# A change to a kernel

A Trainium2 kernel in raw Bass. Each change is traced through the code before it is run; then its result is given, and at the end why.

## The inputs

From the reference program:

~~~python
D_MODEL = 1024
BATCH = 1
SEQ = 128
DEPTH = 2
DEC_BATCH = 1
DEC_SEQ = 512
PAST_LEN = 256
GRID_W = 64
NORM_EPS = 1e-6
ATTN_HEADS = 8
ATTN_KV_HEADS = 2
HEAD_DIM = 64
ATTN_WIDTH = ATTN_HEADS * HEAD_DIM
KV_WIDTH = ATTN_KV_HEADS * HEAD_DIM
Q_BLOCK = 128
ROPE_THETA = 10000.0
ROPE_AXIS_DIM = HEAD_DIM // 2
RET_HEADS = 4
RET_DK = 64
RET_DV = 64
RET_QK_WIDTH = RET_HEADS * RET_DK
RET_WIDTH = RET_HEADS * RET_DV
RET_CHUNK = 128
RET_DECAY_EXP_FWD = 5.0
RET_DECAY_EXP_BWD = 5.5
FOURIER_GROUPS = 4
FOURIER_DIM = 64
FOURIER_WIDTH = FOURIER_GROUPS * FOURIER_DIM
MIX_WIDTH = ATTN_WIDTH + RET_WIDTH + FOURIER_WIDTH
IN_SPLITS = (ATTN_WIDTH, KV_WIDTH, KV_WIDTH, RET_QK_WIDTH, RET_QK_WIDTH, RET_WIDTH, RET_WIDTH, RET_WIDTH, FOURIER_WIDTH)
IN_WIDTH = 2304
D_FF = 2816
N_MOD = 6
kernel_name = "hybrid_diffusion_retention_fourier_gqa_step"
_drawn_inputs = setup_inputs
def setup_inputs(seed: int = 0) -> dict:
    key = jax.random.key(seed)
    ks = jax.random.split(key, 22)
    nrm = jax.random.normal
    f32 = jnp.float32
    d = D_MODEL
    return {
        'x_prompt': nrm(ks[0], (BATCH, SEQ, d), f32),
        'x_sample': nrm(ks[1], (DEC_BATCH, DEC_SEQ, d), f32),
        'c': nrm(ks[2], (DEC_BATCH, d), f32),
        'cache_attn_k': nrm(ks[3], (DEC_BATCH, DEPTH, PAST_LEN, ATTN_KV_HEADS, HEAD_DIM), f32),
        'cache_attn_v': nrm(ks[4], (DEC_BATCH, DEPTH, PAST_LEN, ATTN_KV_HEADS, HEAD_DIM), f32),
        'state_ret': 0.5 * nrm(ks[5], (DEC_BATCH, DEPTH, 2, RET_HEADS, RET_DK, RET_DV), f32),
        'c_ctx': nrm(ks[6], (d,), f32),
        'w_mod': 0.5 * d ** -0.5 * nrm(ks[7], (DEPTH, d, N_MOD * d), f32),
        'b_mod': 0.02 * nrm(ks[8], (DEPTH, N_MOD * d), f32),
        'norm1_w': 1.0 + 0.02 * nrm(ks[9], (DEPTH, d), f32),
        'w_in': d ** -0.5 * nrm(ks[10], (DEPTH, d, IN_WIDTH), f32),
        'q_norm_w': 1.0 + 0.02 * nrm(ks[11], (DEPTH, HEAD_DIM), f32),
        'k_norm_w': 1.0 + 0.02 * nrm(ks[12], (DEPTH, HEAD_DIM), f32),
        'w_out': MIX_WIDTH ** -0.5 * nrm(ks[13], (DEPTH, MIX_WIDTH, d), f32),
        'norm2_w': 1.0 + 0.02 * nrm(ks[14], (DEPTH, d), f32),
        'w_up': d ** -0.5 * nrm(ks[15], (DEPTH, d, 2 * D_FF), f32),
        'conv_w': 3.0 ** -0.5 * nrm(ks[16], (DEPTH, 3, 2 * D_FF), f32),
        'conv_b': 0.02 * nrm(ks[17], (DEPTH, 2 * D_FF), f32),
        'w_down': D_FF ** -0.5 * nrm(ks[18], (DEPTH, D_FF, d), f32),
        'final_norm_w': 1.0 + 0.02 * nrm(ks[19], (d,), f32),
    }
def setup_inputs(seed=0):
    import zlib
    import numpy as np
    out = dict(_drawn_inputs(seed))
    spreads = {}
    factors = {'cache_attn_k': 6.05,
     'cache_attn_v': 4.835,
     'q_norm_w': 8.0,
     'k_norm_w': 3.088,
     'norm2_w': 6.409,
     'conv_b': 6.97,
     'final_norm_w': 2.83}
    for name, (base, spread) in spreads.items():
        noise = np.random.default_rng([zlib.crc32(name.encode()), seed]).standard_normal(out[name].shape)
        drawn = base * np.exp(spread * noise) if base else spread * noise
        out[name] = __import__('jax').numpy.asarray(drawn.astype(out[name].dtype))
    for name, factor in factors.items():
        out[name] = (out[name] * factor).astype(out[name].dtype)
    return out
~~~

## The kernel

This version passes the check below. Parts that the changes do not touch are left out, as marked.

~~~python
from contextlib import ExitStack
import concourse.bass as bass
from concourse import mybir
F32 = mybir.dt.float32
F32R = mybir.dt.float32r
ALU = mybir.AluOpType
ACT = mybir.ActivationFunctionType
AX = mybir.AxisListType
P = 128
D = 1024
KD = D // P
CTX = 128
LAT = 512
TOK = CTX + LAT
NT = TOK // P
TH = TOK // 2
DEPTH = 2
HEADS = 8
HD = 64
# ... lines 20 to 26 left out
CHUNKS = (8, 8, 6)
IN_COLS = (0, 256, 512, 768, 1024, 1280, 2048, 1536, 1792)
U_Q0, U_Q1, U_KV, U_RQ, U_RK, U_RV, U_FX, U_GF, U_GB, U_DFTC, U_COS, U_SIN = range(12)
U_OUT = 12
U_UP = (16, 28, 40)
# ... lines 32 to 39 stand in the diff
                      ("c64l", 128), ("s64l", 128), ("c64c", 128), ("s64c", 128),
                      ("cos", 512), ("sin", 512), ("maskf", 512), ("maskb", 512),
                      ("qdf", 256), ("qdb", 256), ("kdf", 256), ("kdb", 256), ("gam", 4)):
# ... lines 43 to 55 stand in the diff
             "u0", "u1", "ty0f", "by0f", "ty0b", "by0b", "ty1f", "by1f", "ty1b", "by1b")
NC, ND = len(C_USE), len(D_USE)
RS_USE = uses("n1", "q0", "q1", "q2", "q3", "k", "r0f", "r0b", "r1f", "r1b", "n2")
NRS = len(RS_USE)
def program(nc, x_prompt, x_sample, c, cache_k, cache_v, state_ret, c_ctx, w_mod, b_mod, norm1_w, w_in,
# ... lines 61 to 66 left out
    w_mod_v = w_mod.rearrange("l (k p) n -> l p k n", p=P)
    with ExitStack() as ctx:
        def sb(name, shape, dt=F32, stack=None):
            return (stack or ctx).enter_context(nc.sbuf_tensor(name, shape, dt))
# ... lines 71 to 76 stand in the diff
        w_hi = sb("w_hi", [P, 2, 2048], F32R)
# ... lines 78 to 85 stand in the diff
        bmod_l = sb("bmod_l", [P, 48])
        n2_l = sb("n2_l", [P, KD])
# ... lines 88 to 98 left out
        alias = ExitStack()
        tn = sb("tn", [P, 2, TOK], F32, alias)
        hf = sb("hf", [P, 2, TOK], F32, alias)
# ... lines 102 to 107 stand in the diff
        phase = ExitStack()
        kT = sb("kT", [P, TOK], F32, phase)
# ... lines 110 to 113 left out
        rk = sb("rk", [P, NT, 256], F32, ret)
# ... lines 115 to 121 stand in the diff
        sqq = sb("sqq", [P, TOK], F32, tmp)
        rtmp = sb("rtmp", [P, LAT], F32, tmp)
        tmp.close()
        tmp = ExitStack()
        k2 = sb("k2", [P, KEYS], F32, tmp)
        k2_hi = sb("k2_hi", [P, KEYS], F32R, tmp)
        k_past = sb("k_past", [P, 2, P], F32, tmp)
# ... lines 129 to 135 stand in the diff
        a_dec = sb("a_dec", [P, 2, TOK], F32, ret)
# ... lines 137 to 162 left out
        gf = sb("gf", [P, TOK], F32, ffn)
# ... lines 164 to 170 stand in the diff
        y_t = sb("y_t", [P, 2, TOK], F32, ends)
        ends.close()
        psum = ctx.enter_context(nc.psum_tensor("psum", [P, 8, 512], F32))
# ... lines 174 to 201 stand in the diff
        c_done = sem("c_done")
        c_free = sem("c_free")
# ... lines 204 to 208 left out
        tn_ok = sem("tn_ok")
        hf_ok = sem("hf_ok")
        h_hi_ok = sem("h_hi_ok")
        h_ok = sem("h_ok")
# ... lines 213 to 271 left out
        class Chain:
            def __init__(self, e, s):
                self.e, self.s, self.n = e, s, 0
            def link(self, ins):
                ins.then_inc(self.s, 1)
                self.n += 1
                self.e.wait_ge(self.s, self.n)
            def clear(self):
                self.e.sem_clear(self.s)
# ... lines 281 to 290 stand in the diff
            for half_ in range(2):
                sp.dma_start(prm_rows[R_QN:R_KN, half_ * HD:(half_ + 1) * HD], q_norm_w).then_inc(loads, 16)
                sp.dma_start(prm_rows[R_KN:R_END, half_ * HD:(half_ + 1) * HD], k_norm_w).then_inc(loads, 16)
            sp.dma_start(bmod_rows[:, :], flat(b_mod, 2)).then_inc(loads, 16)
            for l in range(DEPTH):
                sp.dma_start(conv_rows[:, l, 0:3, :], conv_w[l].rearrange("t (r n) -> r t n", n=P)).then_inc(loads, 16)
# ... lines 297 to 306 stand in the diff
                    for dst, src in srcs(h):
                        ins = sp.dma_start(dst, src)
# ... lines 309 to 311 left out
            def square_unit(w, L, col, k=8):
                def srcs(h):
                    n = min(4, k - 4 * h) // 2
# ... lines 315 to 323 stand in the diff
                        weights(L, u, square_unit(lambda l, ks, c0: w_in_v[l, :, ks, c0:c0 + 256], L, IN_COLS[u]))
# ... lines 325 to 327 left out
                    else:
                        weights(L, u, lambda h: [(w_stage[:, h, 512 * b:512 * b + 512],
# ... lines 330 to 335 stand in the diff
                sp.dma_start(k_past[:, :, :], cache_k[0, L].rearrange("(t p) g d -> p t (g d)", p=P)).then_inc(kv_in, 16)
                sp.dma_start(v_all[:, 10:14, :], cache_v[0, L].rearrange("(t p) g d -> p t (g d)", p=P)).then_inc(kv_in, 16)
                for e in range(2):
                    sp.dma_start(ret_s0[HD * e:HD * e + HD, :, :, :].rearrange("p r t v -> p (r t) v"),
                                 state_ret[0, L].rearrange("r (t e) d v -> e d (r t) v", e=2)[e]).then_inc(s0_in, 16)
                unit_in(1)
# ... lines 342 to 348 stand in the diff
                        weights(L, U_OUT + 2 * i + s,
                                square_unit(lambda l, ks, c0: w_out_v[l, :, ks, bass.ds(c0, 256)], L, 512 * i + 256 * s))
                first = 0
                for n, up, down in zip(CHUNKS, U_UP, U_DOWN):
                    with sp.Fori(0, n // 2) as i:
                        for s in range(2):
                            col = 256 * i + P * (first + s)
                            for h in range(2):
                                sp.wait_ge(w_split, JOBS * L + 4 * i + 2 * (up + s) + h + 1)
                                v = w_up_v.rearrange("l p k (g n) -> l p k g n", g=2)
                                sp.dma_start(w_stage[:, h, :].rearrange("p (k g n) -> p k g n", k=4, g=2)[:, :, 0, :],
                                             v[L, :, 4 * h:4 * h + 4, 0, bass.ds(col, P)]).then_inc(w_landed[h], 16)
                                sp.dma_start(w_stage[:, h, :].rearrange("p (k g n) -> p k g n", k=4, g=2)[:, :, 1, :],
                                             v[L, :, 4 * h:4 * h + 4, 1, bass.ds(col, P)]).then_inc(w_landed[h], 16)
# ... lines 363 to 376 left out
            sp.dma_start(y_sample[0].rearrange("(t p) n -> p t n", p=P), rows[:, 1:NT, :]).then_inc(stored, 16)
            sp.wait_ge(stored, 16 * 6)
        @block.tensor
        def _(pe):
            def mm(out, lhs, rhs, start=True, stop=True):
                return pe.matmul(out, lhs, rhs, start=start, stop=stop, skip_group_check=True)
            def take(place, L, name):
                s, order, n = (c_free, C_USE, NC) if place == "C" else (d_free, D_USE, ND)
                pe.wait_ge(s, n * L + order[name] + 1)
            def give(place, ins):
                ins.then_inc(c_done if place == "C" else d_done, 1)
            pe.sem_inc(one, 1)
            pe.sem_inc(a_free, 1)
            pe.sem_inc(b_free, 1)
            pe.sem_inc(c_free, 1)
# ... lines 392 to 398 stand in the diff
            pe.sem_inc(pt_ok, 2)
            pe.sem_inc(pv_done, 4)
            pe.sem_inc(o_ok, 2)
            pe.sem_inc(g_ok, 1)
            pe.sem_inc(s_done, 8)
            pe.sem_inc(t_done, 12)
            pe.sem_inc(cv_ok, 2)
            pe.sem_inc(gf_ok, 1)
            pe.sem_inc(sg_ok, 1)
            pe.wait_ge(loads, 16 * 15)
# ... lines 409 to 413 left out
            for k in range(KD):
                if k >= 2:
                    pe.wait_ge(xt_free, k - 1)
# ... lines 417 to 433 stand in the diff
                for t in range(NT):
                    ins = mm(PC[:, 768 + t:769 + t], sq_acc[:, P * t:P * t + P], cst("ones"))
                give("C", ins)
# ... lines 437 to 443 left out
            def spread_heads(L, place, name, rs):
                pe.wait_ge(rs_ok, NRS * L + RS_USE[rs] + 1)
                for t in range(NT):
                    for e in range(2):
                        dst = PC if place == "C" else PD
# ... lines 449 to 470 left out
            def token_job(u, tiles, cols, par):
                a, b = cols
                n = b - a
                for i, t in enumerate(tiles):
                    for k in range(KD):
                        m = 0
                        for w, y in ((w_hi, act_hi), (w_hi, act_lo), (w_lo, act_hi)):
                            ins = mm(pair[par][:, n * i:n * i + n], y[:, k, P * t:P * t + P],
                                     w[:, u % 2, 256 * k + a:256 * k + b], k == 0 and m == 0, k == KD - 1 and m == 2)
# ... lines 480 to 491 stand in the diff
                    take("D", L, f"st{t}")
                    for i in range(NT):
                        ins = mm(PD[:, 2 * i:2 * i + 2], sqq[:, P * i:P * i + P], cst("blk"))
                    give("D", ins)
                def rotate(t):
                    pe.wait_ge(q_copied if t < 4 else k_normed, (4 * L + t if t < 4 else L) + 1)
                    take("D", L, f"rot{t}")
                    src = qT[:, t, CTX:TOK] if t < 4 else kT[:, CTX:TOK]
                    give("D", mm(PD[:, 0:LAT], cst("rot"), src))
                def tile(u, t, last=8):
                    arrive_slot[0] = u % 2
                    def arrive(k):
                        if u == 0 and t == 0:
                            pe.wait_ge(h_ok, 16 * L + k + 1)
# ... lines 506 to 508 left out
                for u in range(9):
                    for t in range(2):
# ... lines 511 to 518 left out
                            tile(u, t)
# ... lines 520 to 525 stand in the diff
                            rotate(j - 2)
                        if j == 6:
                            take("C", L, "kbc")
# ... lines 529 to 608 left out
                def variances(t):
                    for r, w in enumerate("fb"):
                        pe.wait_ge(osq_ok, 4 * L + 2 * t + r + 1)
                        take("D", L, f"ty{t}{w}")
                        for n in range(NT):
                            ins = mm(PD[:, 2 * n:2 * n + 2], o_sq[:, r, P * n:P * n + P], cst("blk"))
                        give("D", ins)
                        take("D", L, f"by{t}{w}")
# ... lines 617 to 623 stand in the diff
                within(0, 0)
# ... lines 625 to 655 left out
                with pe.Fori(0, 2) as i:
                    def scores(q, b):
# ... lines 658 to 662 left out
                        dst = pair[2 + b % 2]
# ... lines 664 to 713 left out
                                feature_job(L, u, square_cols(t), t, k, (act_hi, act_lo) if act is None else (g_hi, g_lo), arrive)
# ... lines 715 to 721 stand in the diff
                            arrive_slot[0] = u % 2
                            for t in range(2):
                                pe.wait_ge(a_free if t == 0 else b_free, UNITS * L + 2 * i + u + 1)
                                def arrive(k, u=u, t=t, s=s):
                                    if first == 0 and s == 0 and t == 0:
                                        pe.wait_ge(h_ok, 16 * L + 8 + k + 1)
# ... lines 728 to 734 stand in the diff
            for t in range(NT):
                ins = mm(PC[:, 768 + t:769 + t], sq_acc[:, P * t:P * t + P], cst("ones"))
            ins.then_inc(c_done, 1)
            pe.wait_ge(rs_ok, NRS * DEPTH + 1)
            for t in range(NT):
                ins = mm(PC[:, P * t:P * t + P], rstd[:, t:t + 1].to_broadcast([P, P]), ident)
            ins.then_inc(c_done, 1)
# ... lines 742 to 749 left out
        def _(act):
# ... lines 751 to 761 left out
            def split_first(L):
                for h in range(2):
                    act.wait_ge(w_landed[h], 32 * UNITS * L + 32)
                    act.activation(w_hi[:, 0, 1024 * h:1024 * h + 1024], w_stage[:, h, :], ACT.Copy).then_inc(w_hi_ok, 1)
            def squares(L, m, at):
                act.wait_ge(x_new, 2 * KD * L + at + m + 1)
                act.wait_ge(sq_used, 2 * KD * L + at + m - 1)
                return act.activation
            def norm(L, first, at):
                for k in range(KD):
                    act.wait_ge(tn_ok, 2 * KD * L + at + k + 1)
                    if k >= 2:
                        act.wait_ge(h_ok, 2 * KD * L + at + k - 1)
                    sc = scale1 if first == 0 else scale2
                    act.activation(hf[:, k % 2, 0:CTX], tn[:, k % 2, 0:CTX], ACT.Identity,
                                   bias=mod[:, first + k, 0:1], scale=sc[:, k, 0:1])
                    chain.link(act.activation(hf[:, k % 2, CTX:TOK], tn[:, k % 2, CTX:TOK], ACT.Identity,
# ... lines 779 to 791 stand in the diff
                norm(L, 0, 0)
                for u in range(9):
                    split(L, u + 1, width=CTX if u + 1 == U_DFTC else 1024)
                    for t in range(2):
# ... lines 796 to 798 left out
                        if j <= 4:
                            dst, w = (qT[:, j, :], 0) if j < 4 else (kT[:, :], 1)
                            copied = act.activation(dst.rearrange("p (h n) -> p h n", h=2), halves(t), ACT.Identity,
                                                    bias=0.0, scale=qk_w[:, w:w + 1])
# ... lines 803 to 813 left out
                        elif u == U_RQ:
                            act.activation(rqT[:, t, :].rearrange("p (h n) -> p h n", h=2), halves(t),
                                           ACT.Copy).then_inc(free, 1)
                        elif u == U_RK:
                            dst = rk[:, 0:4, :] if t == 0 else rk[:, 4:5, :]
# ... lines 819 to 821 left out
                            act.sem_inc(tok_ok, 1)
                            act.sem_inc(free, 1)
                        elif u == U_FX:
                            dst = fx_hi[:, 0:4, :] if t == 0 else fx_hi[:, 4:5, :]
                            n = 1024 if t == 0 else 256
                            act.activation(dst.rearrange("p b n -> p (b n)"), pair[t][:, 0:n],
                                           ACT.Copy).then_inc(fx_hi_ok, 1)
# ... lines 829 to 834 stand in the diff
                    for t in range(2):
# ... lines 836 to 842 left out
                        act.sem_inc(y_ok, 1)
                        act.sem_inc(free, 1)
                for t in range(2):
                    act.wait_ge(c_done, NC * L + C_USE[f"four{t}"] + 1)
                    act.activation(act_hi[:, 6 + t, CTX:TOK], PC[:, 0:LAT], ACT.Copy)
                    act.activation(act_hi[:, 6 + t, 0:CTX], PC[:, LAT:TOK], ACT.Copy).then_inc(four_hi, 1)
# ... lines 849 to 874 left out
                with act.Fori(0, 2) as i:
# ... lines 876 to 884 left out
                    def exps(q):
                        act.wait_ge(t_done, 48 * L + 24 * i + 6 * q + 6)
                        for b in range(4):
                            act.wait_ge(nb_ok, 32 * L + 16 * i + 4 * q + b + 1)
                            at = 4 * (q % 2) + b
# ... lines 890 to 906 left out
                def square_units(first, at, last=False):
                    def two(i, more):
                        for s in range(2):
                            if not (last and isinstance(i, int) and i == 1 and s == 1):
                                split(L, first + s + 1 + (2 * i if isinstance(i, int) else 0), None if isinstance(i, int) else i)
                            if at is not None:
                                for t in range(2):
                                    m = 4 * i + 2 * s + t
                                    act.wait_ge(x_new, 2 * KD * L + at + m + 1)
                                    act.wait_ge(sq_used, 2 * KD * L + at + m - 1)
# ... lines 917 to 920 left out
                    else:
                        with act.Fori(0, 2) as i:
                            two(i, None)
                square_units(U_OUT, KD)
# ... lines 925 to 931 stand in the diff
                            split(L, up + s + 1, i)
                            for t in range(2):
                                act.wait_ge(job_done, JOBS * L + 2 * (up + s) + t + 3 + 4 * i)
# ... lines 935 to 939 left out
                                act.sem_inc(u_ok, 1)
                                act.sem_inc(a_free if t == 0 else b_free, 1)
# ... lines 942 to 944 left out
                            act.wait_ge(gf_ok, NJ * L + 2 * i + first + s + 2)
# ... lines 946 to 951 stand in the diff
            def tell(ins, *sems):
                chain.link(ins)
                for s in sems:
                    dve.sem_inc(s, 1)
# ... lines 956 to 961 left out
            def add_squares(L, m, slot, at):
                dve.wait_ge(sq_ok, 2 * KD * L + at + m + 1)
                tell(dve.tensor_tensor(sq_acc[:, :], sq_acc[:, :], sq[:, slot, :], ALU.add), sq_used)
            def norm(L, which, at):
# ... lines 966 to 969 left out
                dve.wait_ge(c_done, NC * L + C_USE["bc" + which] + 1)
                for k in range(KD + 1):
                    if k < KD:
                        if k >= 2:
                            dve.wait_ge(h_hi_ok, 2 * KD * L + at + k - 1)
# ... lines 975 to 979 left out
                    if k >= 1:
# ... lines 981 to 986 stand in the diff
            dve.memset(sq_acc[:, :], 0.0)
            for k in range(KD):
                dve.wait_ge(xt_ps, k + 1)
                tell(dve.tensor_copy(x[:, k, :], pair[k % 2][:, 0:TOK]), xt_free, x_new)
                if k >= 1:
                    dve.wait_ge(sq_ok, k)
# ... lines 993 to 1009 stand in the diff
                dve.tensor_copy(qk_w[:, 0:1], prm[:, bass.ds(L + R_QN, 1)])
                dve.tensor_copy(qk_w[:, 1:2], prm[:, bass.ds(L + R_KN, 1)])
# ... lines 1012 to 1018 left out
                    chain.link(dve.tensor_tensor(src, src, cst("cos"), ALU.mult))
                    tell(dve.tensor_tensor(rtmp[:, :], PD[:, 0:LAT], cst("sin"), ALU.mult), d_free)
                    chain.link(dve.tensor_tensor(src, src, rtmp[:, :], ALU.add))
                def powers(t):
# ... lines 1023 to 1025 left out
                    tell(dve.tensor_scalar(vsum[:, 0:2 * NT], PD[:, 0:2 * NT], k, k * EPS, ALU.mult, ALU.add), v_ok, d_free)
                for u in range(9):
# ... lines 1028 to 1035 stand in the diff
                            dve.wait_ge(c_done, NC * L + C_USE["kbc"] + 1)
                            tell(dve.tensor_tensor(kT[:, :], kT[:, :], PC[:, 0:TOK], ALU.mult), c_free, k_normed)
                        if j == 8:
# ... lines 1039 to 1045 left out
                            for g in range(2):
                                rows_ = slice(HD * g, HD * g + HD)
                                for half_ in range(2):
                                    to = slice(HD * half_, HD * half_ + HD)
# ... lines 1050 to 1055 left out
                            dve.sem_inc(kp_ok, 1)
                        if u == U_RV:
                            dve.wait_ge(job_done, JOBS * L + j + 3)
                            dst, n = (rv[:, 0:4, :], 1024) if t == 0 else (rv[:, 4:5, :], 256)
                            tell(dve.tensor_copy(dst.rearrange("p b n -> p (b n)"), pair[t][:, 0:n]), rv_ok,
                                 a_free if t == 0 else b_free)
                            dve.wait_ge(c_done, NC * L + C_USE[f"rkt{t}"] + 1)
                            dve.tensor_copy(rkT[:, t, :], PC[:, 0:TOK]).then_inc(c_free, 1)
                        if u == U_FX:
                            dve.wait_ge(fx_hi_ok, 2 * L + t + 1)
                            dst, src, n = (fx_lo[:, 0:4, :], fx_hi[:, 0:4, :], 1024) if t == 0 else (fx_lo[:, 4:5, :], fx_hi[:, 4:5, :], 256)
# ... lines 1067 to 1074 stand in the diff
                for t in range(2):
                    dve.wait_ge(four_hi, 2 * L + t + 1)
                    dve.tensor_tensor(act_lo[:, 6 + t, CTX:TOK], PC[:, 0:LAT], act_hi[:, 6 + t, CTX:TOK].bitcast(F32), ALU.subtract)
                    dve.tensor_tensor(act_lo[:, 6 + t, 0:CTX], PC[:, LAT:TOK], act_hi[:, 6 + t, 0:CTX].bitcast(F32),
                                      ALU.subtract).then_inc(c_free, 1)
# ... lines 1080 to 1104 left out
                def states(t):
# ... lines 1106 to 1114 left out
                    for n in range(3):
                        for r, to, frm, up in ((0, n + 1, n, n + 1), (1, 2 - n, 3 - n, 3 - n)):
                            for e in range(2):
                                rows_ = slice(HD * e, HD * e + HD)
                                at = 512 * r + P * up + HD * e
# ... lines 1120 to 1169 left out
                with dve.Fori(0, 2) as i:
# ... lines 1171 to 1175 left out
                    def maximum(q, b):
                        dve.wait_ge(s_done, 32 * L + 16 * i + 4 * q + b + 9)
                        at = 4 * (q % 2) + b
# ... lines 1179 to 1243 left out
                    chain.clear()
# ... lines 1245 to 1251 stand in the diff
                            split(L, up + s + 1, i)
# ... lines 1253 to 1272 left out
                    chain.clear()
# ... lines 1274 to 1279 stand in the diff
            dve.wait_ge(c_done, NC * DEPTH + 2)
# ... lines 1281 to 1291 left out
        def _(pool):
            pool.memset(half[:, :], -0.5).then_inc(pool_chain, 1)
            pool.wait_ge(pool_chain, 1)
            with pool.Fori(0, DEPTH) as L:
                for name, n in RS_USE.items():
                    pool.wait_ge(v_ok, NRS * L + n + 1)
                    w = NT if name in ("n1", "n2") else 2 * NT
                    if name[0] == "q":
                        dst = q_rs[:, int(name[1]), :, :].rearrange("p t e -> p (t e)")
# ... lines 1301 to 1306 stand in the diff
    f32 = np.float32
    out = np.zeros((P, NCONST), np.float64)
# ... lines 1309 to 1356 left out
def kernel(**inputs):
# ... lines 1358 to 1363 left out
    const, dft = constants(_np)
# ... lines 1365 to 1373 left out
~~~

## The check

Each version is built for the chip and then run in the instruction-level simulator with its race detector on. The run must end, and the outputs must be finite and agree with the reference within bounds. A version can fail by a data race, a semaphore race, a deadlock, NaN or inf, wrong values, a read of memory that it has not written, or a refusal by the build. The simulator fills memory that was never written with NaN and refuses most reads of bytes that still belong to an earlier tile.

## Change 1, to the kernel above

~~~diff
--- before.py
+++ after.py
@@ -32,8 +32,9 @@
 U_DOWN = (24, 36, 46)
 UNITS = 50
 JOBS = 2 * UNITS
-MOD_PRE = 16
-MOD_REST = 32
+MOD_ROUNDS = 4
+MT = KD * MOD_ROUNDS
+V_SH1, V_SC1, V_G1, V_SH2, V_SC2, V_G2 = range(6)
 CONST = {}
 _at = 0
 for _name, _width in (("ident", 128), ("ones", 1), ("blk", 2), ("center", 128), ("rot", 128),
@@ -43,13 +44,14 @@
     CONST[_name] = (_at, _at + _width)
     _at += _width
 NCONST = _at
+CONST_A = CONST["cos"][0]
 R_CC, R_C, R_N1, R_N2, R_FIN, R_QN, R_KN, R_END = 0, 8, 16, 32, 48, 56, 58, 60
 C_BMOD = R_END
 C_CONV = C_BMOD + 96
 NPRM = C_CONV + DEPTH * 4 * 44
 def uses(*names):
     return {n: i for i, n in enumerate(names)}
-C_USE = uses("sum1", "bc1", "kbc", "rkt0", "rkt1", "four0", "four1",
+C_USE = uses("sum1", "bc1", "mod0", "kbc", "mod1", "rkt0", "rkt1", "mod2", "mod3", "four0", "four1",
              "at00", "at01", "cen0f", "cen0b", "at10", "at11", "cen1f", "cen1b",
              "sctx", "sum2", "bc2")
 D_USE = uses("st0", "st1", "rot0", "st2", "rot1", "st3", "rot2", "st4", "rot3", "rot4", "kct", "kcache",
@@ -71,6 +73,9 @@
         def sem(name):
             return ctx.enter_context(nc.semaphore(name))
         x = sb("x", [P, KD, TOK])
+        alias = ExitStack()
+        m_pre_a = sb("m_pre_a", [P, 10, D], F32, alias)
+        alias.close()
         act_hi = sb("act_hi", [P, KD, TOK], F32R)
         act_lo = sb("act_lo", [P, KD, TOK], F32R)
         w_stage = sb("w_stage", [P, 2, 1024])
@@ -78,8 +83,9 @@
         w_lo = sb("w_lo", [P, 2, 2048], F32R)
         const = sb("const", [P, NCONST])
         prm = sb("prm", [P, NPRM])
-        silu_c = sb("silu_c", [P, KD, 2])
-        mod_pre = sb("mod_pre", [P, DEPTH, MOD_PRE, 2])
+        silu_c = sb("silu_c", [P, KD, 32])
+        mod_rows = sb("mod_rows", [P, 256])
+        mod_next = sb("mod_next", [P, 2 * KD, 2])
         mod = sb("mod", [P, 48, 2])
         scale1 = sb("scale1", [P, KD, 2])
         scale2 = sb("scale2", [P, KD, 2])
@@ -102,6 +108,9 @@
         sq = sb("sq", [P, 2, TOK], F32, alias)
         sq_acc = sb("sq_acc", [P, TOK], F32, alias)
         alias.close()
+        alias = ExitStack()
+        m_next = sb("m_next", [P, KD // 2, D], F32, alias)
+        alias.close()
         qT = sb("qT", [P, 4, TOK])
         v_all = sb("v_all", [P, 14, HD])
         kp = sb("kp", [P, 2, KEYS], F32R)
@@ -115,7 +124,7 @@
         rv = sb("rv", [P, NT, 256], F32, ret)
         gate = sb("gate", [P, 2, 2, TOK], F32, ret)
         proj = ExitStack()
-        m_stage = sb("m_stage", [P, 2, KD, P], F32, proj)
+        m_stage = sb("m_stage", [P, 2, D], F32, proj)
         fx_hi = sb("fx_hi", [P, NT, 256], F32R, proj)
         fx_lo = sb("fx_lo", [P, NT, 256], F32R, proj)
         tmp = ExitStack()
@@ -129,7 +138,7 @@
         tmp.close()
         tmp = ExitStack()
         dft_y = sb("dft_y", [P, 2, 2, LAT], F32, tmp)
-        dft_yc = sb("dft_yc", [P, 2, 2, CTX], F32, tmp)
+        dft_yc = m_stage[:, 0, 0:4 * CTX].rearrange("p (t w n) -> p t w n", t=2, w=2)
         tmp.close()
         proj.close()
         k_dec = sb("k_dec", [P, 2, NT, P], F32, ret)
@@ -164,7 +173,7 @@
         ffn.close()
         ends = ExitStack()
         rows = sb("rows", [P, NT, D], F32, ends)
-        m_pre = sb("m_pre", [P, 2, KD, 256], F32, ends)
+        m_pre_b = sb("m_pre_b", [P, 6, D], F32, ends)
         prm_rows = sb("prm_rows", [R_END, P], F32, ends)
         bmod_rows = sb("bmod_rows", [96, P], F32, ends)
         conv_rows = sb("conv_rows", [44, DEPTH, 4, P], F32, ends)
@@ -174,28 +183,37 @@
         pair = [psum[:, 2 * i:2 * i + 2, :].rearrange("p b n -> p (b n)") for i in range(4)]
         PA, PB_, PC, PD = pair
         probs_c = probs[:, 0, :, :].rearrange("p b n -> p (b n)")
-        mod_ps = psum[:, 7, 0:64].rearrange("p (t s) -> p t s", s=2)
+        mod_ps = psum[:, 7, 0:256]
+        mod_tp = PC[:, 768:1024]
+        def m_pre(n):
+            return m_pre_a[:, n, :] if n < 10 else m_pre_b[:, n - 10, :]
         def cst(name, lo=0, hi=None):
             a, b = CONST[name]
             return const[:, a + lo:(b if hi is None else a + hi)]
         ident = cst("ident")
         one = sem("one")
         loads = sem("loads")
+        const_in = sem("const_in")
         row_in = sem("row_in")
-        pre_in = [sem(f"pre_in{i}") for i in range(2)]
-        pre_used = sem("pre_used")
+        pre_in = [sem(f"pre_in{i}") for i in range(4)]
+        next_in = sem("next_in")
+        next_sums = sem("next_sums")
+        next_used = sem("next_used")
+        next_rows = sem("next_rows")
+        next_turned = sem("next_turned")
+        next_ok = sem("next_ok")
         prm_t = sem("prm_t")
         prm_ok = sem("prm_ok")
         silu_ok = sem("silu_ok")
         xt_ps = sem("xt_ps")
         xt_free = sem("xt_free")
-        pre_ps = sem("pre_ps")
         w_landed = [sem(f"w_landed{i}") for i in range(2)]
         w_hi_ok = sem("w_hi_ok")
         w_split = sem("w_split")
         m_landed = [sem(f"m_landed{i}") for i in range(2)]
         m_used = sem("m_used")
-        mod_ok = sem("mod_ok")
+        m_sums = sem("m_sums")
+        m_rows_ok = sem("m_rows_ok")
         job_done = sem("job_done")
         a_free = sem("a_free")
         b_free = sem("b_free")
@@ -281,10 +299,10 @@
                 self.n = 0
         @block.sync
         def _(sp):
-            sp.dma_start(const[:, :], const_d).then_inc(loads, 16)
             flat = lambda a, r: a.rearrange("(r n) -> r n", n=P) if r == 1 else a.rearrange("l (r n) -> (l r) n", n=P)
             sp.dma_start(prm_rows[R_CC:R_C, :], flat(c_ctx, 1)).then_inc(loads, 16)
             sp.dma_start(prm_rows[R_C:R_N1, :], flat(c, 2)).then_inc(loads, 16)
+            sp.dma_start(const[:, 0:CONST_A], const_d[:, 0:CONST_A]).then_inc(loads, 16)
             sp.dma_start(prm_rows[R_N1:R_N2, :], flat(norm1_w, 2)).then_inc(loads, 16)
             sp.dma_start(prm_rows[R_N2:R_FIN, :], flat(norm2_w, 2)).then_inc(loads, 16)
             sp.dma_start(prm_rows[R_FIN:R_QN, :], flat(final_norm_w, 1)).then_inc(loads, 16)
@@ -297,10 +315,9 @@
                 sp.dma_start(conv_rows[:, l, 3, :], conv_b[l].rearrange("(r n) -> r n", n=P)).then_inc(loads, 16)
             sp.dma_start(rows[:, 0, :], x_prompt[0]).then_inc(row_in, 16)
             sp.dma_start(rows[:, 1:NT, :], x_sample[0].rearrange("(t p) n -> p t n", p=P)).then_inc(row_in, 16)
-            with sp.Fori(0, DEPTH) as L:
-                for n in range(8):
-                    sp.wait_ge(pre_used, 8 * L + n + 1)
-                    sp.dma_start(m_pre[:, n % 2, :, :], w_mod_v[L, :, :, 256 * n:256 * n + 256]).then_inc(pre_in[n % 2], 16)
+            for v in range(2):
+                for k in range(KD):
+                    sp.dma_start(m_pre(KD * v + k), w_mod_v[0, :, k, D * v:D * v + D]).then_inc(pre_in[2 * v + k // 4], 16)
             def weights(L, u, srcs):
                 for h in range(2):
                     sp.wait_ge(w_split, JOBS * L + 2 * u + h + 1)
@@ -315,9 +332,9 @@
                     return [(stage(h, n * b, n), w(L, slice(4 * h + n * b, 4 * h + n * b + n), col)) for b in range(2)]
                 return srcs
             def mod_tile(L, n):
-                sp.wait_ge(m_used, MOD_REST * L + n + 1)
-                col = P * (MOD_PRE + n)
-                sp.dma_start(m_stage[:, n % 2, :, :], w_mod_v[L, :, :, col:col + P]).then_inc(m_landed[n % 2], 16)
+                sp.wait_ge(m_used, MT * L + n + 1)
+                col = D * (V_G1 + n // KD)
+                sp.dma_start(m_stage[:, n % 2, :], w_mod_v[L, :, n % KD, col:col + D]).then_inc(m_landed[n % 2], 16)
             with sp.Fori(0, DEPTH) as L:
                 def unit_in(u):
                     if u < 9:
@@ -330,6 +347,8 @@
                                                   dft_d[:, 256 + 2048 * (u - U_COS) + 1024 * h + 512 * b:][:, 0:512])
                                                  for b in range(2)])
                 unit_in(0)
+                with sp.Fori(0, 1 - L):
+                    sp.dma_start(const[:, CONST_A:NCONST], const_d[:, CONST_A:NCONST]).then_inc(const_in, 16)
                 sp.wait_ge(h_ok, 16 * L + 8)
                 mod_tile(L, 0)
                 mod_tile(L, 1)
@@ -342,7 +361,7 @@
                 for u in range(10):
                     unit_in(u + 2)
                     if u < 8:
-                        for n in range(4 * u + 2, min(4 * u + 6, MOD_REST)):
+                        for n in range(4 * u + 2, min(4 * u + 6, MT)):
                             mod_tile(L, n)
                 with sp.Fori(0, 2) as i:
                     for s in range(2):
@@ -392,7 +411,6 @@
             pe.sem_inc(d_free, 1)
             pe.sem_inc(w_split, 2)
             pe.sem_inc(job_done, 2)
-            pe.sem_inc(pre_used, 2)
             pe.sem_inc(m_used, 2)
             pe.sem_inc(qpack, 1)
             pe.sem_inc(exp_ok, 2)
@@ -417,17 +435,28 @@
                 for t in range(NT):
                     ins = pe.transpose(pair[k % 2][:, P * t:P * t + P], rows[:, t, P * k:P * k + P], ident)
                 ins.then_inc(xt_ps, 1)
+            def mod_products(to, src, k):
+                for j in range(4):
+                    ins = mm(to[32 * j:32 * j + 32, :], silu_c[:, k, :], src[:, 256 * j:256 * j + 256], k == 0, k == KD - 1)
+                return ins
+            def turn_mod():
+                for b in range(2):
+                    ins = pe.transpose(mod_tp[:, P * b:P * b + P], mod_rows[:, P * b:P * b + P], ident)
+                return ins
             pe.wait_ge(silu_ok, 1)
-            with pe.Fori(0, DEPTH) as L:
-                for n in range(8):
-                    pe.wait_ge(pre_in[n % 2], 64 * L + 16 * (n // 2) + 16)
-                    for t in range(2):
-                        at = 32 * L + 2 * (2 * n + t)
-                        for k in range(KD):
-                            ins = mm(psum[:, 7, bass.ds(at, 2)], m_pre[:, n % 2, k, P * t:P * t + P],
-                                     silu_c[:, k, :], k == 0, k == KD - 1)
-                    ins.then_inc(pre_used, 1)
+            for v in range(2):
+                if v == 1:
+                    pe.wait_ge(next_rows, 1)
+                    turn_mod().then_inc(next_turned, 1)
+                for k in range(KD):
+                    if k % 4 == 0:
+                        pe.wait_ge(pre_in[2 * v + k // 4], 64)
+                    ins = mod_products(mod_ps, m_pre(KD * v + k), k)
+                ins.then_inc(next_sums, 1)
             pe.wait_ge(xt_free, KD)
+            pe.wait_ge(next_rows, 2)
+            pe.wait_ge(next_ok, 1)
+            turn_mod().then_inc(next_turned, 1)
             def norm(L, which, at):
                 pe.wait_ge(sq_used, at)
                 take("C", L, "sum" + which)
@@ -480,12 +509,30 @@
                             m += 1
                 ins.then_inc(job_done, 1)
             def mod_tiles(L, n):
+                r = n // KD
+                if r and n % KD == 0:
+                    pe.wait_ge(m_rows_ok, MOD_ROUNDS * L + r)
                 for m in (n, n + 1):
-                    pe.wait_ge(m_landed[m % 2], 16 * (MOD_REST // 2) * L + 16 * (m // 2) + 16)
-                    for k in range(KD):
-                        ins = mm(mod_ps[:, m, :], m_stage[:, m % 2, k, :], silu_c[:, k, :], k == 0, k == KD - 1)
+                    pe.wait_ge(m_landed[m % 2], 16 * (MT // 2) * L + 16 * (m // 2) + 16)
+                    ins = mod_products(mod_ps, m_stage[:, m % 2, :], m % KD)
                     ins.then_inc(m_used, 1)
+            def mod_turned(L, r):
+                pe.wait_ge(m_rows_ok, MOD_ROUNDS * L + r + 1)
+                take("C", L, f"mod{r}")
+                give("C", turn_mod())
+            def next_half(L, v, h):
+                with pe.Fori(0, 1 - L):
+                    pe.wait_ge(next_in, 64 * (2 * v + h + 1))
+                    for k in range(4 * h, 4 * h + 4):
+                        ins = mod_products(mod_ps, m_next[:, k % 4, :], k)
+                    ins.then_inc(next_used, 1)
+                    if h == 1:
+                        pe.wait_ge(next_rows, v + 3)
+                        pe.wait_ge(next_ok, v + 2)
+                        pe.wait_ge(c_free, NC + 1)
+                        turn_mod().then_inc(next_turned, 1)
             with pe.Fori(0, DEPTH) as L:
+                pe.wait_ge(next_ok, 2 * L + 2)
                 norm(L, "1", 2 * KD * L + KD)
                 def stat(t):
                     pe.wait_ge(sqq_ok, 5 * L + t + 1)
@@ -520,6 +567,8 @@
                         if u < 8:
                             mod_tiles(L, 4 * u + 2 * t)
                         j = 2 * u + t
+                        if j >= 4 and j % 4 == 0:
+                            mod_turned(L, j // 4 - 1)
                         if 1 <= j <= 5:
                             stat(j - 1)
                         if 2 <= j <= 5:
@@ -617,7 +666,6 @@
                         spread_heads(L, "D", f"by{t}{w}", f"r{t}{w}")
                 pair_free(L, 0, 12)
                 pair_free(L, 1, 12)
-                pe.wait_ge(mod_ok, L + 1)
                 pe.wait_ge(rv_ok, 2 * L + 2)
                 updates(0)
                 at_product(0, 0)
@@ -715,7 +763,7 @@
                 square_units(U_OUT, 8, None)
                 norm(L, "2", 2 * KD * L + 2 * KD)
                 first = 0
-                for n, up, down in zip(CHUNKS, U_UP, U_DOWN):
+                for v, n, up, down in zip(range(3), CHUNKS, U_UP, U_DOWN):
                     with pe.Fori(0, n // 2) as i:
                         for s in range(2):
                             u = up + s
@@ -728,7 +776,11 @@
                                     if t == 0 and k % 4 == 0:
                                         pe.wait_ge(w_split, JOBS * L + 4 * i + 2 * u + k // 4 + 3)
                                 feature_job(L, u, square_cols(t), t, 8, arrive=arrive)
+                    if v < 2:
+                        next_half(L, v, 0)
                     square_units(down, n, lambda k, first=first: pe.wait_ge(g_ok, NJ * L + first + k + 2))
+                    if v < 2:
+                        next_half(L, v, 1)
                     first += n
             pe.wait_ge(sq_used, KD * (2 * DEPTH + 1))
             pe.wait_ge(c_free, NC * DEPTH + 1)
@@ -779,13 +831,18 @@
                                               bias=mod[:, first + k, 1:2], scale=sc[:, k, 1:2]))
                     act.activation(act_hi[:, k, :], hf[:, k % 2, :], ACT.Copy).then_inc(h_hi_ok, 1)
             act.wait_ge(prm_ok, 1)
-            act.activation(silu_c[:, :, :].rearrange("p k s -> p s k"),
+            act.activation(silu_c[:, :, 0:2].rearrange("p k s -> p s k"),
                            prm[:, R_CC:R_N1].rearrange("p (s k) -> p s k", s=2), ACT.Silu).then_inc(silu_ok, 1)
             for k in range(KD):
                 act.wait_ge(x_new, k + 1)
                 if k >= 2:
                     act.wait_ge(sq_used, k - 1)
                 act.activation(sq[:, k % 2, :], x[:, k, :], ACT.Square).then_inc(sq_ok, 1)
+            for v in range(2):
+                act.wait_ge(next_sums, v + 1)
+                if v == 1:
+                    act.wait_ge(next_turned, 1)
+                act.activation(mod_rows[:, :], mod_ps, ACT.Copy).then_inc(next_rows, 1)
             with act.Fori(0, DEPTH) as L:
                 chain.clear()
                 split_first(L)
@@ -829,6 +886,12 @@
                         elif u in (U_GF, U_GB):
                             act.activation(gate[:, u - U_GF, t, :].rearrange("p (h n) -> p h n", h=2), halves(t),
                                            ACT.Silu).then_inc(free, 1)
+                        if j < 16 and j % 4 == 3:
+                            r = j // 4
+                            act.wait_ge(m_used, MT * L + KD * r + KD + 2)
+                            if r:
+                                act.wait_ge(c_done, NC * L + C_USE[f"mod{r - 1}"] + 1)
+                            act.activation(mod_rows[:, :], mod_ps, ACT.Copy).then_inc(m_rows_ok, 1)
                 act.wait_ge(kp_ok, L + 1)
                 for u in (U_DFTC, U_COS, U_SIN):
                     split(L, u + 1)
@@ -925,7 +988,7 @@
                 chain.clear()
                 norm(L, 24, KD)
                 first = 0
-                for n, up, down in zip(CHUNKS, U_UP, U_DOWN):
+                for v, n, up, down in zip(range(3), CHUNKS, U_UP, U_DOWN):
                     with act.Fori(0, n // 2) as i:
                         chain.clear()
                         for s in range(2):
@@ -946,6 +1009,10 @@
                             act.activation(g_hi[:, 2 * i + s, :], gf[:, :], ACT.Copy).then_inc(g_hi_ok, 1)
                     first += n
                     square_units(down, 2 * KD if first == NJ else None, last=first == NJ)
+                    if v < 2:
+                        with act.Fori(0, 1 - L):
+                            act.wait_ge(next_used, 2 * v + 2)
+                            act.activation(mod_rows[:, :], mod_ps, ACT.Copy).then_inc(next_rows, 1)
         @block.vector
         def _(dve):
             chain = Chain(dve, dve_chain)
@@ -981,6 +1048,7 @@
                         dve.wait_ge(h_hi_ok, 2 * KD * L + at + k)
                         dve.tensor_tensor(act_lo[:, k - 1, :], hf[:, (k - 1) % 2, :], act_hi[:, k - 1, :].bitcast(F32),
                                           ALU.subtract).then_inc(h_ok, 1)
+            dve.memset(silu_c[:, :, :], 0.0)
             dve.wait_ge(prm_t, 1)
             chain.link(dve.tensor_copy(prm[:, :], PC[:, 0:NPRM]))
             dve.sem_inc(prm_ok, 1)
@@ -993,17 +1061,19 @@
                     tell(dve.tensor_tensor(sq_acc[:, :], sq_acc[:, :], sq[:, (k - 1) % 2, :], ALU.add), sq_used)
             dve.wait_ge(sq_ok, KD)
             tell(dve.tensor_tensor(sq_acc[:, :], sq_acc[:, :], sq[:, (KD - 1) % 2, :], ALU.add), sq_used)
-            dve.wait_ge(pre_used, 8 * DEPTH + 2)
-            for l in range(DEPTH):
-                ins = dve.tensor_tensor(mod_pre[:, l, :, :], psum[:, 7, 32 * l:32 * l + 32].rearrange("p (t s) -> p t s", s=2),
-                                        prm[:, C_BMOD + 48 * l:C_BMOD + 48 * l + MOD_PRE]
-                                        .rearrange("p (t o) -> p t o", o=1).to_broadcast([P, MOD_PRE, 2]), ALU.add)
-            chain.link(ins)
+            def by_group(v, n):
+                return v.rearrange("p (t o) -> p t o", o=1).to_broadcast([P, n, 2])
+            def add_bias(dst, bias):
+                src = mod_tp.rearrange("p (b j q) -> p j b q", b=2, j=4)[:, :, :, 0:2]
+                return dve.tensor_tensor(dst.rearrange("p (j b) s -> p j b s", j=4), src,
+                                         bias.rearrange("p (j b o) -> p j b o", j=4, o=1).to_broadcast([P, 4, 2, 2]), ALU.add)
+            for v in range(2):
+                dve.wait_ge(next_turned, v + 1)
+                tell(add_bias(mod_next[:, KD * v:KD * v + KD, :], prm[:, C_BMOD + KD * v:C_BMOD + KD * v + KD]), next_ok)
             with dve.Fori(0, DEPTH) as L:
                 chain.clear()
-                def by_group(v, n):
-                    return v.rearrange("p (t o) -> p t o", o=1).to_broadcast([P, n, 2])
-                dve.tensor_copy(mod[:, 0:MOD_PRE, :], mod_pre[:, L, :, :])
+                dve.wait_ge(next_ok, 2 * L + 2)
+                dve.tensor_copy(mod[:, 0:2 * KD, :], mod_next[:, :, :])
                 dve.tensor_copy(bmod_l[:, :], prm[:, bass.ds(48 * L + C_BMOD, 48)])
                 dve.tensor_copy(n2_l[:, :], prm[:, bass.ds(KD * L + R_N2, KD)])
                 dve.tensor_copy(conv_l[:, :, :].rearrange("p a b -> p (a b)"), prm[:, bass.ds(176 * L + C_CONV, 176)])
@@ -1028,8 +1098,15 @@
                     split(L, u + 1, width=CTX if u + 1 == U_DFTC else 1024)
                     for t in range(2):
                         j = 2 * u + t
+                        if j >= 4 and j % 4 == 0:
+                            r = j // 4 - 1
+                            dve.wait_ge(c_done, NC * L + C_USE[f"mod{r}"] + 1)
+                            at = KD * (V_G1 + r)
+                            tell(add_bias(mod[:, at:at + KD, :], bmod_l[:, at:at + KD]), c_free)
                         if 1 <= j <= 5:
                             powers(j - 1)
+                        if j == 2:
+                            dve.wait_ge(const_in, 16)
                         if 2 <= j <= 5:
                             rope(j - 2, qT[:, j - 2, CTX:TOK])
                         if j == 6:
@@ -1067,8 +1144,6 @@
                             tell(dve.tensor_tensor(dst.rearrange("p b n -> p (b n)"), pair[t][:, 0:n],
                                                    src.rearrange("p b n -> p (b n)").bitcast(F32), ALU.subtract), fx_ok,
                                  a_free if t == 0 else b_free)
-                dve.wait_ge(m_used, MOD_REST * (L + 1) + 2)
-                tell(dve.tensor_tensor(mod[:, MOD_PRE:48, :], mod_ps, by_group(bmod_l[:, MOD_PRE:48], MOD_REST), ALU.add), mod_ok)
                 chain.link(dve.scalar_tensor_tensor(scale2[:, :, :], mod[:, 32:40, :], 1.0, by_group(n2_l[:, :], KD), ALU.add, ALU.mult))
                 for u in (U_DFTC, U_COS, U_SIN):
                     split(L, u + 1)
@@ -1245,7 +1320,7 @@
                 square_units(U_OUT, 16, KD)
                 norm(L, "2", KD)
                 first = 0
-                for n, up, down in zip(CHUNKS, U_UP, U_DOWN):
+                for v, n, up, down in zip(range(3), CHUNKS, U_UP, U_DOWN):
                     with dve.Fori(0, n // 2) as i:
                         chain.clear()
                         for s in range(2):
@@ -1274,6 +1349,11 @@
                     if first == NJ:
                         chain.link(dve.memset(sq_acc[:, :], 0.0))
                     square_units(down, 40, 2 * KD if first == NJ else None, last=first == NJ)
+                    if v < 2:
+                        with dve.Fori(0, 1 - L):
+                            dve.wait_ge(next_turned, v + 3)
+                            add_bias(mod_next[:, KD * v:KD * v + KD, :],
+                                     prm[:, C_BMOD + 48 + KD * v:C_BMOD + 48 + KD * v + KD]).then_inc(next_ok, 1)
             chain.clear()
             dve.wait_ge(c_done, NC * DEPTH + 1)
             tell(dve.tensor_scalar(vsum[:, 0:NT], PC[:, 768:768 + NT], EPS, None, ALU.add), v_ok)
@@ -1301,6 +1381,15 @@
                     else:
                         dst = rstd[:, 0:w]
                     pool.tensor_tensor(dst, vsum[:, 0:w], half[:, 0:w], ALU.pow).then_inc(rs_ok, 1)
+                with pool.Fori(0, 1 - L):
+                    for n in range(4):
+                        if n == 0:
+                            pool.wait_ge(h_ok, 2 * KD)
+                        else:
+                            pool.wait_ge(next_used, n)
+                        for k in range(4):
+                            at = 4 * (n % 2) + k
+                            pool.dma_start(m_next[:, k, :], w_mod_v[1, :, at, D * (n // 2):D * (n // 2) + D]).then_inc(next_in, 16)
             pool.wait_ge(v_ok, NRS * DEPTH + 1)
             pool.tensor_tensor(rstd[:, 0:NT], vsum[:, 0:NT], half[:, 0:NT], ALU.pow).then_inc(rs_ok, 1)
 def constants(np):
~~~

### Trace

1. Hunks in order.
- Constants: `MOD_PRE`/`MOD_REST` go; `MOD_ROUNDS = 4`, `MT = 32`, `V_*` and `CONST_A` come. `C_USE` gains mod0..mod3.
- Buffers: `m_pre_a` under `act_hi`/`act_lo`, `silu_c` widened to 32 columns, `mod_rows`, `mod_next`, and `m_next` under `qT`/`v_all`/`kp`. `m_stage` is reshaped, `dft_yc` becomes a view of it, and `m_pre_b` joins `ends`.
- PSUM: `mod_ps` is bank 7, columns 0:256; `mod_tp` is `PC[:, 768:1024]`, bank 5.
- Semaphores: `const_in`, four `pre_in`, the `next_*` set, `m_sums` and `m_rows_ok` come; `pre_used`, `pre_ps` and `mod_ok` go.
- SP: split const load, 16 `m_pre` loads, row-shaped `mod_tile`.
- PE: `mod_products`, `turn_mod`, `mod_turned`, `next_half`. ACT: copies into `mod_rows`. DVE: memset, `add_bias`. Pool: 16 DMAs into `m_next`.

2. Space. `m_pre_a` is 10*1024*4 = 40960 B; `act_hi` plus `act_lo` is 2*20480 = 40960 B, an exact cover, so `w_stage` is untouched. Persistent growth is 960+1024+128-256 = 1856 B. `ends` grows 8192 B in a region shared with `phase`. The total cannot be formed, because allocations are left out.

3. Product geometry. `mm(to[32*j:32*j+32, :], silu_c[:, k, :], src[:, 256*j:256*j+256], ...)` has K=128, M=32, N=256, so the output is [32,256] at partitions 0, 32, 64, 96. These are legal column tiles. Four groups are open in one bank, each with its start flag at k==0. The Trainium skill's PSUM page makes the zero region bank × written quadrant, so each start clears only its own quadrant.

4. Layout after the transpose. Row 32j+s, column 128b+c holds modulation column 256j+128b+c for stream s. After `turn_mod` it sits at partition c, column 128b+32j+s. `"p (b j q) -> p j b q"` with q=32, sliced 0:2, gives (j,b,s); the destination tile is 2j+b, and 128*(2j+b) matches. The bias uses the same split. Values are right.

5. Zero columns of `silu_c`. `dve.memset(silu_c...)` precedes the linked copy of `prm` and `prm_ok`; ACT waits `prm_ok` before writing columns 0:2, and PE waits `silu_ok`. VectorE is a strict FIFO, so the linked later instruction covers the memset. All 32 columns are written.

6. Preamble. Loads n=0..15 go to `pre_in[2*v + k//4]`, four each, 64; PE waits 64 on each. v=0 ends with next_sums=1; ACT copies, next_rows=1; PE turns, next_turned=1, then v=1 overwrites bank 7 after that wait. ACT's second copy waits next_turned 1. The second turn waits next_ok 1, so DVE has finished reading bank 5. L=0 starts with next_ok 2, before `sum1` writes bank 5. ACT's squares come first and need only DVE, which is not yet waiting on turns. No cycle. `act_hi` is first written by ACT after next_sums 2, so no reader of `m_pre_a` remains.

7. `loads`: moving const keeps one increment: 6 with const, 4 for q/k, 1 for bmod, 4 for conv = 15. The rest, from cos on, is first read visibly at DVE j=2, behind `const_in` 16. Possible earlier readers in left-out lines cannot be seen; ident, blk and rot lie in the first part.

8. Rounds. PE at j does tiles 2j and 2j+1. Round 0 spans j=0..3, `m_used` reaching 2+8=10; ACT at j=3 waits 0+8+2=10. Round 2 ends at j=11, 26 = 16+8+2. Round 3 ends at j=15 with 34; ACT waits 24+8+2=34. L=1 adds 32. The new round's first tile waits `m_rows_ok` 4L+r, so bank 7 is not overwritten under ACT. ACT waits c_done of mod{r-1} before rewriting `mod_rows`. For r=0 at L=1, PE has passed next_ok 4, later than every earlier turn.

9. SP supply. The round's last tile n=8r+7 is 4u+3 with u=2r+1, issued after `unit_in(u+2)`, which needs unit u+1 split; that split stands at the top of u on both engines. ACT's new wait cannot starve it.

10. C order. mod0 at j=4, kbc at 6, mod1 at 8, rkt0/rkt1 with DVE consumers at j=10 and 11, mod2 at 12, mod3 at 16, then four. DVE consumes in that order, its mod block standing ahead of the kbc and rkt blocks. PE's rkt lines are left out; if they stand at j=10 and 11, the order agrees.

11. Does another D use with a start flag clear bank 7 while a sum is open across jobs? `stat` writes PD columns below 10, `rotate` writes `PD[:, 0:LAT]`, both bank 6. The job pairs printed are 0 and 1, banks 0..3. kct and kcache are left out; the old version kept results in bank 7 columns 0:64 over this same stretch, so a 640-wide use was impossible, but a use at columns from 64 up is not excluded by printed lines. A risk, no shown fault.

12. `mod_ok` removed. It kept later PE writes of bank 7 from DVE's read. The reader is now ACT, and `mod_turned(L, 3)` at j=16 waits m_rows_ok 4L+4 before `updates(0)` and what follows. Closed. `scale2` needs mod[32:40], round 2, linked at j=12.

13. `dft_yc` is 512 floats in `m_stage[:, 0]`. Tile 30 was read by PE at j=15, before DFT jobs; L=1 loads wait h_ok 24. Safe.

14. `m_next`, 16384 B, lies over tn, hf, sq and the first 1024 B of `sq_acc`, as well as `qT`, `v_all` and part of `kp`. Pool waits h_ok 16: the last subtraction of norm 2, later than every tn/hf read, the sum2 product and attention. The next `sq_acc` memset is at first==NJ, v=2, after DVE waited next_turned 4; ACT's squares follow next_used 4. The refill of `v_all` at L=1 waits h_ok 24.

15. `next_half` counts. Pool n=0 lands 64; PE waits 64 and gives next_used 1; n=1 lands 128, used 2; n=2, 3 give 192 and 256. ACT waits 2 and 4. Turns wait next_rows 3 and 4, next_ok 2 and 3, and c_free NC+1, all L=0 uses freed. DVE raises next_ok to 3 and 4; L=1 waits 4 on PE and DVE. Sources `4*(n%2)+k`, column `D*(n//2)` match `m_next[:, k % 4]`. At L=1 `Fori(0, 1 - L)` has no trips. Bank 7 holds its partial sum through the down job, which writes the job pairs.

16. No printed line fails. The riskiest new access is the Pool DMA over the norm buffers, closed by `pool.wait_ge(h_ok, 2 * KD)` in front and the waits on next_used/next_turned behind. What remains open is the left-out kct/kcache banks, rkt placement, the space total and zero-trip loops. The forecast is a pass.

Verdict before the run: it passes the check (chance of passing: 77 in 100).

### Result

The version failed with a data race.

~~~text
RaceCondition: Single-core race (core 0)
WRITE(tn) without proper synchronization with prior op WRITE(m_next) that updates next_in to 272, but this WRITE only waited on next_in >= 256. The prior op is SDMA packets on SWDGE queue 0 (qPoolDynamic) engines 0,1,2,3,4,5,6,7,8,9,10,11,12,13,14,15 (#16 on engine 0).
Prior Instruction I-9692 :  PL DMACopy wait:S[h_ok]>=16 out=[dt.float32@m_next_set:[[4096, 128], [1, 1024]]] in=[dt.float32@in_w_mod_dram_set+6291456:[[6144, 128], [1, 1024]]] queue=qPoolDynamic mode=Copy oob_is_err=True cce_op=AluOpType.bypass single_packet=False ant_dge_precooked=False  update:S[next_in]+=16
Current Instruction I-8356 : DVE TensorTensor wait:S[c_done]>=R[DVE_tmp_7618] out=[dt.float32@tn_set:[[1280, 128], [1, 640]]] in=[dt.float32@x_set:[[5120, 128], [1, 640]], dt.float32@psum_set+2048:[[4096, 128], [1, 640]]] op=AluOpType.mult  update:S[tn_ok]++1
~~~

## Trying a fix

The message's prior line is Pool's copy into `m_next` from `w_mod` offset 6291456, which is layer 1, n=0, k=0. It raises `next_in` to 272 = 17*16. Layer 0 has exactly 16 such copies, ending at 256, so the body guarded by `Fori(0, 1 - L)` likely runs once even with count zero, against step 15. Its `h_ok` wait of 16 is already met at L=1, so it races with the DVE norm's product into `tn`. The change's zero-trip loops and fixed counts set this off. This repair does not rest on skipping: the body runs once per layer, with every count moved by L. That needs no conditional form unseen in the code. The guarded const load has the same slip; it moves before the loop. The final sum also waits for the last `next_ok`, since both use bank 5.

~~~diff
--- before.py
+++ after.py
@@ -336,4 +336,5 @@
                 col = D * (V_G1 + n // KD)
                 sp.dma_start(m_stage[:, n % 2, :], w_mod_v[L, :, n % KD, col:col + D]).then_inc(m_landed[n % 2], 16)
+            sp.dma_start(const[:, CONST_A:NCONST], const_d[:, CONST_A:NCONST]).then_inc(const_in, 16)
             with sp.Fori(0, DEPTH) as L:
                 def unit_in(u):
@@ -348,6 +349,4 @@
                                                  for b in range(2)])
                 unit_in(0)
-                with sp.Fori(0, 1 - L):
-                    sp.dma_start(const[:, CONST_A:NCONST], const_d[:, CONST_A:NCONST]).then_inc(const_in, 16)
                 sp.wait_ge(h_ok, 16 * L + 8)
                 mod_tile(L, 0)
@@ -522,14 +521,13 @@
                 give("C", turn_mod())
             def next_half(L, v, h):
-                with pe.Fori(0, 1 - L):
-                    pe.wait_ge(next_in, 64 * (2 * v + h + 1))
-                    for k in range(4 * h, 4 * h + 4):
-                        ins = mod_products(mod_ps, m_next[:, k % 4, :], k)
-                    ins.then_inc(next_used, 1)
-                    if h == 1:
-                        pe.wait_ge(next_rows, v + 3)
-                        pe.wait_ge(next_ok, v + 2)
-                        pe.wait_ge(c_free, NC + 1)
-                        turn_mod().then_inc(next_turned, 1)
+                pe.wait_ge(next_in, 256 * L + 64 * (2 * v + h + 1))
+                for k in range(4 * h, 4 * h + 4):
+                    ins = mod_products(mod_ps, m_next[:, k % 4, :], k)
+                ins.then_inc(next_used, 1)
+                if h == 1:
+                    pe.wait_ge(next_rows, 2 * L + v + 3)
+                    pe.wait_ge(next_ok, 2 * L + v + 2)
+                    pe.wait_ge(c_free, NC * L + NC + 1)
+                    turn_mod().then_inc(next_turned, 1)
             with pe.Fori(0, DEPTH) as L:
                 pe.wait_ge(next_ok, 2 * L + 2)
@@ -784,4 +782,5 @@
                     first += n
             pe.wait_ge(sq_used, KD * (2 * DEPTH + 1))
+            pe.wait_ge(next_ok, 2 * DEPTH + 2)
             pe.wait_ge(c_free, NC * DEPTH + 1)
             for t in range(NT):
@@ -1011,7 +1010,6 @@
                     square_units(down, 2 * KD if first == NJ else None, last=first == NJ)
                     if v < 2:
-                        with act.Fori(0, 1 - L):
-                            act.wait_ge(next_used, 2 * v + 2)
-                            act.activation(mod_rows[:, :], mod_ps, ACT.Copy).then_inc(next_rows, 1)
+                        act.wait_ge(next_used, 4 * L + 2 * v + 2)
+                        act.activation(mod_rows[:, :], mod_ps, ACT.Copy).then_inc(next_rows, 1)
         @block.vector
         def _(dve):
@@ -1351,8 +1349,7 @@
                     square_units(down, 40, 2 * KD if first == NJ else None, last=first == NJ)
                     if v < 2:
-                        with dve.Fori(0, 1 - L):
-                            dve.wait_ge(next_turned, v + 3)
-                            add_bias(mod_next[:, KD * v:KD * v + KD, :],
-                                     prm[:, C_BMOD + 48 + KD * v:C_BMOD + 48 + KD * v + KD]).then_inc(next_ok, 1)
+                        dve.wait_ge(next_turned, 2 * L + v + 3)
+                        add_bias(mod_next[:, KD * v:KD * v + KD, :],
+                                 prm[:, C_BMOD + 48 + KD * v:C_BMOD + 48 + KD * v + KD]).then_inc(next_ok, 1)
             chain.clear()
             dve.wait_ge(c_done, NC * DEPTH + 1)
@@ -1382,13 +1379,12 @@
                         dst = rstd[:, 0:w]
                     pool.tensor_tensor(dst, vsum[:, 0:w], half[:, 0:w], ALU.pow).then_inc(rs_ok, 1)
-                with pool.Fori(0, 1 - L):
-                    for n in range(4):
-                        if n == 0:
-                            pool.wait_ge(h_ok, 2 * KD)
-                        else:
-                            pool.wait_ge(next_used, n)
-                        for k in range(4):
-                            at = 4 * (n % 2) + k
-                            pool.dma_start(m_next[:, k, :], w_mod_v[1, :, at, D * (n // 2):D * (n // 2) + D]).then_inc(next_in, 16)
+                for n in range(4):
+                    if n == 0:
+                        pool.wait_ge(h_ok, 2 * KD * L + 2 * KD)
+                    else:
+                        pool.wait_ge(next_used, 4 * L + n)
+                    for k in range(4):
+                        at = 4 * (n % 2) + k
+                        pool.dma_start(m_next[:, k, :], w_mod_v[1, :, at, D * (n // 2):D * (n // 2) + D]).then_inc(next_in, 16)
             pool.wait_ge(v_ok, NRS * DEPTH + 1)
             pool.tensor_tensor(rstd[:, 0:NT], vsum[:, 0:NT], half[:, 0:NT], ALU.pow).then_inc(rs_ok, 1)
~~~

At L=1 Pool now waits `h_ok` 32, after every norm access to `tn`, and later users wait for 512 of `next_in` through PE. The per-layer steps are 256, 4, 2, 2 and 2 for `next_in`, `next_used`, `next_rows`, `next_turned` and `next_ok`. Layer 1 repeats the work into an unread `mod_next`; space is unchanged. The remaining risks are the left-out final lines over these buffers and a fault hidden behind this first report. A pass is likely. Chance of passing: 85 in 100.

The patched version passed the check.

The pass confirms that the bodies with counts moved by L are free of the race; it does not show how `Fori` treats a zero count, and it was not run on a chip. The fault is cured: Pool's layer 1 copies now follow norm 2. Given up are the skip, since layer 1 repeats 16 copies and their products for nothing, and the const load's place behind unit 0's weights. The const and final `next_ok` hunks were not tested alone.

## Why change 1 failed

The rule that decides the case: a body under `Fori(0, 1 - L)` may be entered at L=1, so every wait in it has to hold there too. It comes from the message's count: 272 is a seventeenth copy, and layer 0 issues 16. Before the change no printed Pool line issued a DMA, no printed loop had a count of zero, and `m_pre` was filled ahead of the layers.

A chip that enters the body at L=1 would be harmed: the surplus weights land over `tn`, `hf`, `sq` and the start of `sq_acc` with no wait between (not run). The Trainium skill's DMA page makes the completion semaphore the ordering an author has.

The trace in hindsight. Step 15 is wrong: "At L=1 `Fori(0, 1 - L)` has no trips." A skip at the loop's head was assumed, never checked, and step 16 then listed zero-trip loops as open yet forecast a pass. The printed code could have been traced both ways: if the body is entered once at L=1, `next_used` >= n is already satisfied as well, so nothing paces the refills of `m_next`. The other printed loops have 2 or more trips (`DEPTH`, `Fori(0, 2)`, `n // 2` = 4, 4, 3), so the passing kernel's printed loops never tested a zero count.

Step 14 closed the overlay with `h_ok` 16 for layer 0 alone; layer 1 needs 32, which the patched version waits for. A surplus PE body would also run `turn_mod` into bank 5 behind the stale `c_free` NC+1 (not run). The layer 0 arithmetic of steps 14 and 15, with the 16384 B overlay and the 256 count, holds. Step 16's "No printed line fails" and its claim that the Pool DMA is closed by `pool.wait_ge(h_ok, 2 * KD)` are false for layer 1.

To carry over. When a change gates work with a loop whose trip count can be zero at run time, do not assume the body is skipped; trace it as entered once and see whether its absolute semaphore waits are already met.
